# Gated recurrent mixer, biased attention and routed experts with modulated norms

A Trainium2 kernel in Tile, and a series of changes to it. Each change is traced through the code, then its result is given.

The kernel runs a recurrent mixer block, dense up and down blocks, 16-head attention with a bias, and eight routed experts, in that order, on one core. Weights stream through single-slot pools that `Weights` and `Tiles` hand on, and most large products are three matmuls on float32r high and low parts. The Tensor engine accumulates in eight one-bank PSUM tiles; the Scalar and Vector engines empty them into SBUF, and the Pool engine takes part of the elementwise work. The framework derives the semaphores from the accesses to each tile, while `MIXER`, `STEPS` and the `manual_schedule` blocks fix the order of issue.

## The inputs

The reference program's inputs, by name, type and shape:

~~~text
x: float32 [1, 256, 1024]
c: float32 [1, 1024]
ctx: float32 [1, 256, 1024]
c_ctx: float32 [1024]
ada_w: float32 [2, 1024, 6144]
ada_b: float32 [2, 6144]
norm_g: float32 [2, 2, 1024]
rg_w_in: float32 [1, 1024, 2048]
rg_conv_w: float32 [1, 4, 1024]
rg_conv_b: float32 [1, 1024]
rg_wa: float32 [1, 2, 4, 256, 256]
rg_ba: float32 [1, 2, 1024]
rg_wi: float32 [1, 2, 4, 256, 256]
rg_bi: float32 [1, 2, 1024]
rg_lambda: float32 [1, 2, 1024]
rg_w_out: float32 [1, 1024, 1024]
na_w_qkv: float32 [1, 1024, 3072]
na_q_g: float32 [1, 64]
na_k_g: float32 [1, 64]
na_rpb: float32 [1, 16, 15, 31]
na_w_o: float32 [1, 1024, 1024]
ft_w_out: float32 [0, 1024, 1024]
ffn_w_gu: float32 [1, 1024, 7168]
ffn_w_down: float32 [1, 3584, 1024]
moe_router: float32 [1, 1024, 8]
moe_w_gu: float32 [1, 8, 1024, 7168]
moe_w_down: float32 [1, 8, 3584, 1024]
~~~

## The kernel

This version passes the check below. Parts that the changes do not touch are left out, as marked.

~~~python
from contextlib import ExitStack
from functools import partial
import numpy as np
import concourse.bass as bass
import concourse.tile as tile
from concourse import bacc as _bacc
from concourse import mybir
from concourse.bass import ds
from concourse.bass_utils import run_bass_kernel_spmd
F32 = mybir.dt.float32
F32R = mybir.dt.float32r
I32 = mybir.dt.int32
AF = mybir.ActivationFunctionType
OP = mybir.AluOpType
AX = mybir.AxisListType
PSUM = bass.MemoryType.PSUM
P = 128
D = 1024
KT = D // P
T = 256
NT = 2 * T
FF = 3584
FT = FF // P
NE = 8
HEADS = 16
EPS = 1e-6
BIG = 4096.0
C_ADAB, C_G, C_CW, C_CB, C_BA, C_BI, C_LAM, C_QG, C_KG, C_EPS = 0, 96, 128, 160, 168, 184, 200, 216, 217, 218
C_SEL2, C_SEL8 = 219, 223
C_LT = 231
C_SLOT = C_LT + 64
NCOL = C_SLOT + 4
MIXER = (
    "gz.0. conv.5. gz.1. ada.0. in.6. in.7. ada.1. conv.1. gelu.0. conv.2. gelu.1. conv.0. ada.2. "
    "conv.4. decay.0. conv.6. gate.0. gate.2. conv.7. gate.1. sig.0. gate.3. coef.0. sig.2. ada.3. ada.4. "
    "w.0.pd coef.2. one.2. conv.3. sig.1. ada.5. sig.3. ada.6. one.0. coef.1. gz.2. sqrt.2. ada.7. x.0. sqrt.0. "
    "scan.0.d coef.3. gz.3. x.2. gate.4. one.3. gate.6. gate.5. gelu.2. w.5.ap one.1. sqrt.3. sqrt.1. gelu.3. "
    "gate.7. ada.8. gz.4. scan.3.d gz.5. sig.5. sig.4. scan.2.d sig.6. sig.7. coef.5. gate.8. "
    "scan.1.d coef.6. gate.9. gated.0.add coef.7. gate.10. gate.11. gated.1.ppd x.1. coef.4. one.5. gelu.5. one.7. gelu.4. "
    "ada.9. one.4. sqrt.5. one.6. sqrt.6. scan.5.d sqrt.7. scan.7.p scan.6.d sqrt.4. sig.9. sig.10. sig.8. "
    "scan.4.d sig.11. coef.11. coef.10. ada.10. gated.2.ppd gated.3.apd ada.11. coef.9. one.10. one.11. coef.8. one.9. "
    "sqrt.10. sqrt.11. gate.12. one.8. gate.14. sqrt.9. sqrt.8. gate.13. gate.15. scan.11.d sig.15. sig.12. w.8.pd sig.14. "
    "scan.9.p sig.13. scan.8.p scan.10.p coef.12. gated.5.pdd gated.4.ppd w.9.ad gz.6. coef.14. mod.1. gz.7. coef.13. "
    "one.14. one.12. coef.15. po.0. one.13. gelu.6. x.5. one.15. sqrt.12. sqrt.13. po.1. sqrt.14. scan.12.d po.2. scan.14.d "
    "mod.0. po.3. sqrt.15. po.4. w.10.ad scan.13.p po.5. gelu.7. scan.15.p x.7. gated.6.adp gated.7.adp x.4. x.6. po.6. "
    "w.1.pd po.7. x.3.")
NPO = 1
STEPS = [('operands', 4), ('score', 3), ('maxima', 3), ('exps', 2), ('turned', 1), ('values', 0), ('values_split', -1),
         ('normed', 2), ('turned_split', 1), ('scaled', 2)]
NW, NU, NM, NR, LEAD = 7, 45, 8, 7, 3
UP_PIECES, DOWN_PIECES = ((4, 4), (8,), (8,), (4,)), (5, 5, 4)
G = 32
NG = P // G
def ADAS(i):
    return (i > 0) + (i == 27)
class Cut:
    def __init__(self, parts):
        self.parts = parts
    def __getitem__(self, at):
        o = at[1].start or 0
        return self.parts[o // 512][:, o % 512:at[1].stop - o // 512 * 512]
class Weights:
    def __init__(self, nc, raw, hi, plan, q, split):
        self.nc, self.raw, self.hi, self.plan, self.q, self.split = nc, list(raw), hi, plan, q, split
        self.i = self.dma = self.spl = 0
# ... lines 66 to 68 left out
    def _dma(self):
        while self.raw and self.dma < self.end:
            key, src, width, split = self.plan[self.dma]
            pool = self.raw.pop(0)
            r = pool.tile([P, 2048], F32, name="raw", tag="w")
            if self.dma:
                self.q.dma_start(r[:, :width], src)
            else:
                self.first_halves = [(r[:, h:h + width // 2], src[:, h:h + width // 2]) for h in (0, width // 2)]
            self.t[self.dma] = [r, None, None, pool]
            self.dma += 1
        if self.dma == len(self.plan):
            self.after.free += self.raw
            self.raw = []
            self.after.load()
    def _split(self, n):
        self._dma()
        while self.spl < min(n, self.dma):
            key, src, width, split = self.plan[self.spl]
            if split:
                t = self.t[self.spl]
                if split == "cut":
                    t[1], t[2] = (Cut([self.part("w", F32R) for _ in range(4)]) for _ in range(2))
                    for j in range(0, 2048, 512):
                        s = slice(j, j + 512)
                        self.nc.scalar.activation(t[1][:, s], t[0][:, s], AF.Copy)
                        self.nc.vector.tensor_tensor(t[2][:, s], t[0][:, s], t[1][:, s].bitcast(F32), op=OP.subtract)
                    self.raw.append(t[3])
                    self.spl += 1
                    self._dma()
                    continue
                self.in_two()()
                continue
            self.spl += 1
            self._dma()
    def in_two(self, how=None, lazy=False):
        self._dma()
        assert self.spl < self.dma
        key, src, width, split = self.plan[self.spl]
        t = self.t[self.spl]
        hi = self.hi.tile([P, 2048], F32R, name="whi", tag="w")
        pool = self.spare.pop(0)
        lo = pool.tile([P, 2048], F32R, name="wlo", tag="w")
        pieces = 2 if self.spl >= self.fine else 1
        cuts = [slice(i * width // pieces, (i + 1) * width // pieces) for i in range(pieces)]
        def high(part=None):
            for s in cuts if part is None else cuts[part:part + 1]:
                if how and how[0] == "p":
                    self.nc.gpsimd.tensor_scalar(hi[:, s], t[0][:, s], 1.0, 0.0, op0=OP.mult, op1=OP.add)
                else:
                    self.nc.scalar.activation(hi[:, s], t[0][:, s], AF.Copy)
        eng = self.nc.gpsimd if split == "pool" or how and how[1] == "p" else self.nc.vector
        def rest(part=None):
            for s in cuts if part is None else cuts[part:part + 1]:
                eng.tensor_tensor(lo[:, s], t[0][:, s], hi[:, s].bitcast(F32), op=OP.subtract)
            if part == 0:
                return
            self.spare.append(t[3])
            t[1:] = hi, lo, pool
            self.spl += 1
            self._dma()
        if lazy:
            return high, rest
        high()
        return rest
    def split_next(self, how=None):
        self._dma()
        while self.spl < self.dma and not self.plan[self.spl][3]:
            self.spl += 1
# ... lines 138 to 140 left out
            self.in_two(how)()
        else:
            self._split(self.spl + 1)
    def get(self, key, hold=False):
        i = self.i
        assert self.plan[i][0] == key, (self.plan[i][0], key)
        self.raw += self.whole
        self.whole = []
        self._split(i + self.split)
        while self.spl <= i:
            if self.plan[self.spl][3]:
                self.split_next("ad")
            else:
                self.spl += 1
        assert i < self.spl and i < self.dma
        self.i += 1
        r, hi, lo, pool = self.t.pop(i)
        w = self.plan[i][2]
        if self.plan[i][3] == "cut":
            return hi, lo
        if self.plan[i][3]:
            self.raw.append(pool)
            return hi[:, :w], lo[:, :w]
        if hold:
            return r[:, :w], pool
        self.whole = [pool]
        return r[:, :w]
class Tiles:
    def __init__(self, nc, free, plan, q):
        self.nc, self.free, self.plan, self.q = nc, list(free), plan, q
        self.i = self.dma = 0
        self.t, self.held = {}, []
    def load(self):
        while self.free and self.dma < len(self.plan):
            pool = self.free.pop(0)
            r = pool.tile([P, 2048], F32, name="raw", tag="w")
            self.q.dma_start(r, self.plan[self.dma][1])
            self.t[self.dma] = r, pool
            self.dma += 1
    def get(self, key):
        assert self.plan[self.i][0] == key and self.i < self.dma, (self.i, self.dma)
        r, pool = self.t.pop(self.i)
        self.held.append(pool)
        self.i += 1
        return r
    def release(self):
        self.free += self.held
        self.held = []
        self.load()
def build(tc, a, out):
    nc = tc.nc
    MIXER_STEPS = []
# ... lines 193 to 195 left out
    with tc.tile_pool(name="k", bufs=1) as kp, \
            tc.tile_pool(name="hi", bufs=2) as hip, \
            tc.tile_pool(name="sm", bufs=4) as sp, tc.tile_pool(name="xp", bufs=4) as xp, tc.tile_pool(name="xq", bufs=1) as xq, tc.tile_pool(name="ps", bufs=8, space=PSUM) as pp, ExitStack() as steady, ExitStack() as stack:
        wp = [steady.enter_context(tc.tile_pool(name=f"w{i}", bufs=1)) for i in range(NW)]
        up = stack.enter_context(tc.tile_pool(name="u", bufs=NU))
        def X(name, dt=F32):
            t = xp.tile([P, 512], dt, name=name, tag="x")
            return t
        eights = {}
        def X8(name, k, pool=xq, dt=F32):
            if k < 4:
                return X(name, dt)
            if name not in eights:
                eights[name] = [pool.tile([P, 2048], dt, name=name, tag="w"), 4]
            t = eights[name]
            t[1] -= 1
            if not t[1]:
                del eights[name]
            return t[0][:, (k - 4) * 512:(k - 3) * 512]
        def U(name, dt=F32):
            nonlocal up
            t = up.tile([P, 512], dt, name=name, tag="u")
            return t
        def PS(name):
            t = pp.tile([P, 512], F32, name=name, tag="p")
            return t
        def small(name, shape, dt=F32):
            t = sp.tile(shape, dt, name=name)
            return t
        act, tt, stt, ts = nc.scalar.activation, nc.vector.tensor_tensor, nc.vector.scalar_tensor_tensor, nc.vector.tensor_scalar
        mm = nc.tensor.matmul
        def mm3(ps, wl, wr, first, last):
            (lh, ll), (rh, rl) = wl, wr
            mm(ps, lhsT=lh, rhs=rh, start=first, stop=False)
            mm(ps, lhsT=lh, rhs=rl, start=False, stop=False)
            mm(ps, lhsT=ll, rhs=rh, start=False, stop=last)
        def pool_copy(out, x):
            return nc.gpsimd.tensor_scalar(out, x, 1.0, 0.0, op0=OP.mult, op1=OP.add)
        def split_lo(lo, x, hi):
            tt(lo, x, hi.bitcast(F32), op=OP.subtract)
        cols = kp.tile([P, NCOL], F32, name="cols")
        cst = kp.tile([P, 4, P], F32, name="cst")
        ones, ident, tri, iota = (cst[:, i] for i in range(4))
        cT = kp.tile([P, KT, 2], F32, name="cT")
        cz = kp.tile([P, KT, 32], F32, name="cz")
        mod = kp.tile([P, 2, 6, KT, 2], F32, name="mod")
        A = kp.tile([P, 4, KT, 2], F32, name="A")
        rt = kp.tile([P, KT, NE], F32, name="rt")
        zp = [kp.tile([P, 2, T + 4], F32, name=f"zp{i}", tag=f"s{i}") for i in range(2)]
        qz = [kp.tile([P, 2, T], F32R, name=f"qz{i}", tag=f"s{i + 2}") for i in range(2)]
        def col(i, n=1):
            return cols[:, i:i + n]
        plan = []
        def add(key, src, width=2048, split=True):
            plan.append((key, src, width, split))
        for q in range(4):
            add("xz", a["w_xz"][q], 1536)
        for what, n, how in MIXER_STEPS:
            if what == "in" and n == 6:
                add("xz", a["w_xzb"])
            elif what == "ada":
                add("ada0c", a["ada0c"][n], split=False)
            elif what == "gate" and n % 4 == 0:
                add(what, a["w_gate"][n // 4], split=False)
            elif what == "gz" and n % 2 == 0:
                add(what, a["w_gz"][n // 2])
        for i in range(4):
            add("wout", a["w_out"][i])
        order = []
        for q in range(4):
            for i in range(7):
                order.append(("up", 7 * q + i))
                if i == 0 and q:
                    order.append(("down", q - 1))
        order.append(("down", 3))
        left = list(range(28))
        for what, i in order:
# ... lines 273 to 294 left out
        M = Tiles(nc, [], plan2, nc.sync)
        W = Weights(nc, wp, hip, plan, nc.sync, 2)
# ... lines 297 to 329 left out
        adab = col(C_ADAB, 96).rearrange("p (l c f) -> p l c f", l=2, c=6)
        def ada_dve(raw, l, c, f, vs):
            for v in vs:
                acc = small("acc", [P, 1])
# ... lines 334 to 337 left out
                nc.vector.tensor_tensor_reduce(scr, raw[:, 512:], scb[:, v, 512:], 1.0, acc,
                                               op0=OP.mult, op1=OP.add, accum_out=mod[:, l, c, f, v:v + 1])
        def set_A(n, f0, f1, vs=slice(0, 2)):
            l, i = divmod(n, 2)
            nv = vs.stop - vs.start
            g = cols[:, C_G + n * KT + f0:C_G + n * KT + f1].unsqueeze(2).to_broadcast([P, f1 - f0, nv])
            stt(A[:, n, f0:f1, vs], mod[:, l, 3 * i + 1, f0:f1, vs], 1.0, g, op0=OP.add, op1=OP.mult)
        class Norm:
# ... lines 346 to 354 left out
            def add(self, k, xk, vs=None):
                vs = vs or self.vs
                sq = self.sum if k == 0 and self.sum is not None else U("sq")
                for h, xv in self._cut(xk, vs):
                    act(sq[:, h], xv, AF.Square)
                t = slice(vs[0] * T, (vs[-1] + 1) * T)
                if k == 0:
                    self.sum = sq
                else:
                    tt(self.sum[:, t], self.sum[:, t], sq[:, t], op=OP.add)
# ... lines 365 to 368 left out
            def factors(self, s=None, vs=None):
# ... lines 370 to 376 left out
                nc.vector.reciprocal(s[:, b], s[:, b])
            def turned(self, vs=None):
                vs = vs or self.vs
                self.r = self.r if self.r is not None else PS("rstd")
# ... lines 381 to 399 left out
        HALF = [slice(0, T), slice(T, NT)]
        def boundary(w2, hk, nk, done, nrm, xs, key):
            wn = []
            def old(v, m, ks):
                if ks[0] == 0:
                    po[v, m] = PS("po")
# ... lines 406 to 449 left out
        LAT = slice(T, NT)
# ... lines 451 to 485 left out
        for k in range(KT):
# ... lines 487 to 493 left out
            for f in range(6):
# ... lines 495 to 498 left out
                if f == 3 and k in (1, 3, 5):
                    W._split(W.i + 1)
                mm3(pz[f], [w[:, o + f * P:o + f * P + P] for w in wz], h0[k], k == 0, k == 7)
        W.fine = len(plan)
        qg8 = kp.tile([P, 1], F32, name="qg8")
        ts(qg8, col(C_QG), 0.125, None, op0=OP.mult)
        W.split = 2
        del x
        for i in range(2):
            nc.vector.memset(qz[i].bitcast(F32), 0.0)
        c4 = kp.tile([P, 16], F32, name="c4")
        cm8 = kp.tile([P, 16], F32, name="cm8")
        z, gl, ys, wg, wz, ri, ada_ps, po = {}, {}, {}, {}, {}, {}, {}, {}
        x = {}
        W.split = 0
        def two_parts(name, src, how):
            hi = U(name + "hi", F32R)
            lo = U(name + "lo", F32R)
            if how[0] == "p":
                pool_copy(hi, src)
            else:
                act(hi, src, AF.Copy)
            (nc.gpsimd if how[1] == "p" else nc.vector).tensor_tensor(lo, src, hi.bitcast(F32), op=OP.subtract)
            return hi, lo
        def do_w(n, how):
            W.split_next(how)
        def do_in(f, how):
# ... lines 526 to 532 left out
            del wz[f]
        def do_decay(n, how):
            lam = col(C_LAM, 16)
            y0, y1, y2 = (small(f"sp{i}", [P, 16]) for i in range(3))
# ... lines 537 to 549 left out
            ts(cm8, y2, -8.0, None, op0=OP.mult)
        def do_conv(f, how):
            b = zp[f % 2]
            act(b[:, :, 2:T + 2], pz[f].rearrange("p (s t) -> p s t", s=2), AF.Copy)
            pz[f] = None
            t = X8("z", f)
            tv = t.rearrange("p (s t) -> p s t", s=2)
            act(tv, b[:, :, 0:T], AF.Identity, bias=col(C_CB + f), scale=col(C_CW + f))
            for j in range(1, 4):
                stt(tv, b[:, :, j:j + T], col(C_CW + j * KT + f), tv, op0=OP.mult, op1=OP.add)
            z[f] = t
        def do_gz(f, how):
            if f % 2 == 0:
                wz[f] = wz[f + 1] = W.get("gz")
            ps = PS("pgz")
            for k in range(KT):
                o = k * 256 + f % 2 * P
                mm3(ps, [w[:, o:o + P] for w in wz[f]], h0[k], k == 0, k == KT - 1)
            gl[f] = ps
            del wz[f]
        def do_gelu(f, how):
            t = U("gl")
            act(t, gl[f], AF.Gelu_apprx_tanh)
            gl[f] = t
        def do_gate(i, how):
            n, d, m = i // 4, i // 2 % 2, i % 2
            if i % 4 == 0:
                w, held = W.get("gate", True)
                wg[n] = w.rearrange("p (d g k m) -> p d g k m", d=2, g=2, k=2), held
            for g in range(2):
                ps = PS("pg")
                for k in range(2):
                    mm(ps, lhsT=wg[n][0][:, d, g, k, m * P:(m + 1) * P], rhs=z[2 * n + k], start=k == 0, stop=k == 1)
                ri[i, g] = ps
            if i % 4 == 3:
                W.raw.append(wg.pop(n)[1])
                W._dma()
        def do_sig(i, how):
            n, d, m = i // 4, i // 2 % 2, i % 2
            for g in range(2):
                t = U("ri")
                act(t, ri[i, g], AF.Sigmoid, bias=col((C_BI if g else C_BA) + d * KT + 2 * n + m))
                ri[i, g] = t
        def do_coef(i, how):
            n, d, m = i // 4, i // 2 % 2, i % 2
            e, r = ri[i, 0], ri[i, 1]
            nc.gpsimd.tensor_tensor(r, r, z[2 * n + m], op=OP.mult)
            t = U("th")
            c = d * KT + 2 * n + m
# ... lines 599 to 606 left out
        def do_sqrt(i, how):
            e = ri[i, 0]
            act(e, e, AF.Sqrt, scale=-1.0)
# ... lines 610 to 647 left out
        def do_mod(g, how):
# ... lines 649 to 659 left out
            for c in range(nc_):
                for h in range(2):
                    tt(mod[:, 0, 2 + 2 * g + c, 4 * h:4 * h + 4], pv[:, c, h],
                       adab[:, 0, 2 + 2 * g + c, 4 * h:4 * h + 4].unsqueeze(2).to_broadcast([P, 4, 2]), op=OP.add)
        def do_po(k, how):
            for j in range(NPO):
                if k == 0:
                    wz["po", j] = W.get("wout")
                for m in range(2):
                    if k == 0:
                        po[2 * j + m] = PS("po")
                    o = k * 256 + m * P
                    mm3(po[2 * j + m], [w[:, o:o + P] for w in wz["po", j]], ys[k], k == 0, k == KT - 1)
        steps = dict(w=do_w, decay=do_decay, conv=do_conv, gz=do_gz, gelu=do_gelu, gate=do_gate, sig=do_sig, coef=do_coef,
                     one=do_one, sqrt=do_sqrt, scan=do_scan, gated=do_gated, x=do_x, ada=do_ada, mod=do_mod, po=do_po)
        steps["in"] = do_in
        needs = {"sqrt": ["one"], "scan": ["sqrt"], "coef": ["sig", "decay"], "one": ["coef"], "gelu": ["gz"], "sig": ["gate"]}
        done = set()
        for what, n, how in MIXER_STEPS:
            for w in needs.get(what, []):
                assert (w, 0 if w == "decay" else n) in done
            if what in ("po", "ada") and n % 8:
                assert (what, n - 1) in done
            if what == "mod":
                assert ("ada", 4 * n + 7) in done
            if what == "gated":
                assert ("gelu", n) in done
                for d in range(2):
                    assert ("scan", 4 * (n // 2) + 2 * d + n % 2) in done
            done.add((what, n))
            steps[what](n, how)
        scb = kp.tile([P, 2, D], F32, name="scb", tag="scb")
        nc.gpsimd.dma_start(scb, bass.AP(tensor=a["c2"].tensor, offset=a["c2"].offset, ap=[[0, P], [D, 2], [1, D]]))
        nc.gpsimd.dma_start(rt, a["router"])
        set_A(1, 0, KT)
        started.close()
        del h0, z, gl, ri, wg, wz, pz
        def residual(xk, ps, l, c, k, vs=(0, 1)):
            for v in vs:
                h = slice(v * T, (v + 1) * T)
                stt(xk[:, h], ps[:, h], mod[:, l, c, k, v:v + 1], xk[:, h], op0=OP.mult, op1=OP.add)
        turning = ExitStack()
        turning.enter_context(tc.manual_schedule())
        nrm = Norm(1)
        W.split = 2
        for d in range(6):
            if d // 2 < NPO:
                ps = po.pop(d)
            else:
                if d % 2 == 0:
# ... lines 710 to 717 left out
        def wout_done(d, ps, v):
            residual(x[d], ps, 0, 2, d, (v,))
            nrm.add(d, x[d], (v,))
# ... lines 721 to 734 left out
        for what, i in order:
# ... lines 736 to 761 left out
            else:
                if i == 3:
                    nrm = Norm(2)
                    xl = kp.tile([P, KT, T], F32, name="xl", tag="scb")
# ... lines 766 to 802 left out
        def sel(i, f):
            return sels[2 * i + f // 4][:, f % 4 * P:(f % 4 + 1) * P]
# ... lines 805 to 813 left out
            def rest():
                for i in range(2):
                    mm(ps[:, :n], lhsT=sel(0, f), rhs=two[i][:, :n], start=f + i == 0, stop=f + i == KT)
# ... lines 817 to 822 left out
        def normalize(f, x, g, two, n):
            ps = PS("pb")
            for i in range(2):
                mm(ps[:, :n], lhsT=sel(1, f), rhs=two[i][:, :n], start=i == 0, stop=i == 1)
            stt(x, x, g, ps[:, :n], op0=OP.mult, op1=OP.mult)
# ... lines 828 to 864 left out
        def finish_norms(step):
            nonlocal rq
            if step == 0:
                while late:
                    late.pop(0)()
                rq = factors(psq, T)
            for f in (2 * step, 2 * step + 1):
                if step < 2:
                    normalize(4 + f, kraw[4 + f], col(C_KG), rk, NT)
                else:
                    normalize(f - 4, qraw[f - 4], qg8, rq, T)
        rq = None
        ks, biases, scores, probs, pts, vs, os_ = {}, {}, {}, {}, {}, [[None] * 2 for _ in range(4)], {}
        def operands(h):
            p, e = divmod(h, 2)
            r0 = 64 * e
            bias = U("bias")
            nc.sync.dma_start(bias, a["bias"][h])
            biases[h] = bias
            if e == 0:
                hi = U("khi", F32R)
                lo = U("klo", F32R)
                act(hi, kraw[p], AF.Copy)
                nc.gpsimd.tensor_tensor(lo, kraw[p], hi.bitcast(F32), op=OP.subtract)
                ks[p] = hi, lo
                kraw[p] = None
            if h == 14:
                W.raw.append(xq)
                W._dma()
            qh, ql = qz[e][:, 0], qz[e][:, 1]
            act(qh[r0:r0 + 64], qraw[p][r0:r0 + 64], AF.Copy)
            nc.gpsimd.tensor_tensor(ql[r0:r0 + 64], qraw[p][r0:r0 + 64], qh[r0:r0 + 64].bitcast(F32), op=OP.subtract)
        def score(h):
            p, e = divmod(h, 2)
            qh, ql = qz[e][:, 0], qz[e][:, 1]
            scores[h] = []
            for qt in range(2):
                q = slice(qt * P, (qt + 1) * P)
                ps = PS("ps")
                mm3(ps, (qh[:, q], ql[:, q]), ks[p], True, True)
                scores[h].append((ps, U("pt"), small("st", [P, 8])))
            if e == 1:
                del ks[p]
        def maxima(h):
            bias = biases.pop(h)
            for qt, (ps, pt, st) in enumerate(scores[h]):
                nc.vector.tensor_reduce(st[:, 0:1], ps[:, :T], axis=AX.X, op=OP.max)
                nc.vector.tensor_tensor_reduce(ps[:, T:], ps[:, T:], bias[:, qt * T:(qt + 1) * T], 1.0, st[:, 0:1],
                                               op0=OP.add, op1=OP.max, accum_out=st[:, 1:2])
                ts(st[:, 2:3], st[:, 1:2], -1.0, None, op0=OP.mult)
        def exps(h):
            for ps, pt, st in scores[h]:
                act(pt, ps, AF.Exp, bias=st[:, 2:3], accum_out=st[:, 3:4])
        def normed(h):
            probs[h] = []
            for ps, pt, st in scores.pop(h):
                nc.vector.reciprocal(st[:, 4:5], st[:, 3:4])
                probs[h].append((pt, st))
        def scaled(h):
            for pt, st in probs[h]:
                nc.gpsimd.tensor_scalar(pt, pt, st[:, 4:5], 0.0, op0=OP.mult, op1=OP.add)
        def turned(h):
            pr = probs.pop(h)
            ps = [PS("ptt") for _ in range(2)]
            for qt in range(2):
                for t in range(4):
                    o = t % 2 * T + qt * P
                    nc.tensor.transpose(ps[t // 2][:, o:o + P], pr[qt][0][:, t * P:(t + 1) * P], ident)
            pts[h] = ps
        def turned_split(h):
            for j in range(2):
                ps = pts[h][j]
                hi = U("pthi", F32R)
                lo = U("ptlo", F32R)
                act(hi, ps, AF.Copy)
                split_lo(lo, ps, hi)
                pts[h][j] = hi, lo
        pos_ = {}
        def values(h):
            p = h // 2
            pt = pts.pop(h)
            po = PS("po")
            for t in range(4):
                v = [w[:, (p % 4) * P:(p % 4 + 1) * P] for w in vs[t][p // 4]]
                mm3(po[:, :T], v, [w[:, (t % 2) * T:(t % 2 + 1) * T] for w in pt[t // 2]], t == 0, t == 3)
            pos_[h] = po
        def values_split(h):
            p, e = divmod(h, 2)
            r0 = 64 * e
            po = pos_.pop(h)
            if e == 0:
                os_[p] = X8("ot", p, lent, F32R)
            ot = os_[p]
            act(ot[r0:r0 + 64, :T], po[r0:r0 + 64, :T], AF.Copy)
            split_lo(ot[r0:r0 + 64, T:], po[r0:r0 + 64, :T], ot[r0:r0 + 64, :T])
        def step(i):
            for f, d in STEPS:
                if 0 <= i + d < HEADS and (early is False or d > 1):
                    locals_[f](i + d)
        locals_ = dict(operands=operands, score=score, maxima=maxima, exps=exps, turned=turned, turned_split=turned_split,
                       values=values, values_split=values_split, normed=normed, scaled=scaled)
        early = True
        for c in range(2):
            pv = [PS("pv") for _ in range(4)]
            for kh in range(2):
                w2 = W.get("wv")
                if c and kh:
                    lent = W.raw.pop()
                for t in range(4):
                    for kk in range(4):
                        k = 4 * kh + kk
                        mm3(pv[t], [h[:, t * P:(t + 1) * P] for h in hs[k]], [w[:, kk * 512:(kk + 1) * 512] for w in w2],
                            k == 0, k == KT - 1)
                    if c == 0 and 4 * kh + t < 6:
                        finish_norms(4 * kh + t)
                if c == 0 and kh == 0:
                    cb = kp.tile([P, NE], F32, name="cb")
                    pb = PS("pb")
                    for k in range(KT):
                        mm(pb[:, :NE], lhsT=mod[:, 1, 3, k, 1:2].to_broadcast([P, P]), rhs=rt[:, k], start=k == 0, stop=k == KT - 1)
                    nc.vector.tensor_copy(cb, pb[:, :NE])
                if c == 0 and kh == 1:
                    for i in range(-6, -4 + LEAD):
                        step(i)
            for t in range(4):
                hi = U("vhi", F32R)
                lo = U("vlo", F32R)
                act(hi, pv[t], AF.Copy)
                split_lo(lo, pv[t], hi)
                vs[t][c] = hi, lo
        del hs, pv
        early = False
        with tc.manual_schedule():
            for i in range(-4 + LEAD, HEADS + 3):
                step(i)
        del vs, kraw, qraw
        stack.close()
        up = stack.enter_context(tc.tile_pool(name="m", bufs=NM, reuse_waits="tile"))
        M.free += [stack.enter_context(tc.tile_pool(name=f"m{i}", bufs=1, reuse_waits="tile")) for i in range(NR)]
        otp = stack.enter_context(tc.tile_pool(name="ot", bufs=1, reuse_waits="tile"))
        mtp = stack.enter_context(tc.tile_pool(name="mt", bufs=1, reuse_waits="tile"))
        W.split = 1
        stack.enter_context(tc.manual_schedule())
        exact = U("exact", F32R)
        onesr, trir = exact[:, :P], exact[:, P:2 * P]
        act(onesr, ones, AF.Copy)
        act(trir, tri, AF.Copy)
        ht = [[kp.tile([P, 512], F32, name="ht", tag=f"s{2 * q + h}") for h in range(2)] for q in range(2)]
        nrm = Norm(3, (1,))
        pl = [PS("pl") for _ in range(2)]
        def project(d, w2):
            ps = PS("po")
            for k in range(KT):
                o = k * 256 + (d % 2) * P
# ... lines 1019 to 1026 left out
        def logits(d, t):
            for q in range(2):
                mm(pl[q][:, :NE], lhsT=t[:, q * P:(q + 1) * P], rhs=rt[:, d], start=d == 0, stop=d == KT - 1)
# ... lines 1030 to 1035 left out
        rs = kp.tile([P, 4], F32, name="rs")
# ... lines 1037 to 1054 left out
        lg = kp.tile([P, 2, NE], F32, name="lg")
        for q in range(2):
            stt(lg[:, q], pl[q][:, :NE], rs[:, 2 + q:3 + q], cb, op0=OP.mult, op1=OP.add)
        gates = kp.tile([P, 2, NE], F32, name="gates")
        pos = kp.tile([P, 2, NE], F32, name="pos")
        sel = kp.tile([P, 2 * NE], F32R, name="sel")
# ... lines 1061 to 1087 left out
        ng = kp.tile([P, NE], F32, name="ng")
        ngi = kp.tile([P, NE], I32, name="ngi")
# ... lines 1090 to 1093 left out
        mosti = kp.tile([P, 1], I32, name="mosti")
# ... lines 1095 to 1102 left out
        def onehots(pos_e):
            oh = U("oh")
            for q in range(2):
                ts(oh[:, q * P:(q + 1) * P], iota, pos_e[:, q:q + 1], rs[:, 2 + q:3 + q], op0=OP.is_equal, op1=OP.mult)
            return oh
        def gather(oh, h):
            ps = PS("pgx")
            for k in range(4):
                for q in range(2):
                    mm(ps[:, k * P:(k + 1) * P], lhsT=ht[q][h][:, k * P:(k + 1) * P],
                       rhs=oh[:, q * P:(q + 1) * P], start=q == 0, stop=q == 1)
            xg = X("xg")
            for k in range(4):
                o, b = slice(k * P, (k + 1) * P), mod[:, 1, 3, 4 * h + k, 1:2]
                if k % 2:
                    act(xg[:, o], ps[:, o], AF.Identity, bias=b)
                else:
                    ts(xg[:, o], ps[:, o], b, None, op0=OP.add)
            return xg
        def way_back(pos_e, gate_e):
            ps = PS("pw")
            for i, v in enumerate((pos_e, gate_e)):
                for q in range(2):
                    nc.tensor.transpose(ps[:, i * T + q * P:i * T + (q + 1) * P], v[:, q:q + 1].to_broadcast([P, P]), ident)
            oht = otp.tile([P, NG * T], F32R, name="oht")
            gs = small("gs", [P, NG])
            scr = U("scr")
            for g in range(NG):
                o = oht[:, g * T:(g + 1) * T]
                ts(o, ps[:, :T], col(C_SLOT + g), None, op0=OP.is_equal)
                nc.vector.tensor_tensor_reduce(scr[:, :T], ps[:, T:], o.bitcast(F32), 1.0, 0.0, op0=OP.mult, op1=OP.add,
                                               accum_out=gs[:, g:g + 1])
            return oht, gs
        def up_jobs(ps, xg, w, c, i, g):
            n = 512 if c < 3 else T
            for k in (i,) if c < 3 else (2 * i, 2 * i + 1):
                for q in range(4):
                    o = 0 if c < 3 else (k % 2) * D
                    mm(ps[g][G * q:G * (q + 1), :n], lhsT=xg[k // 4][:, (k % 4) * P + g * G:(k % 4) * P + (g + 1) * G],
                       rhs=w[:, o + q * n:o + (q + 1) * n], start=k == 0, stop=k == KT - 1, tile_position=(0, G * q),
                       skip_group_check=True)
        def down_jobs(ps, w, i, g):
            for j in range(2):
                for h in range(2):
                    q = 2 * h + j
                    mm(ps[g][G * q:G * (q + 1)], lhsT=mt[:, (g * FT + 2 * i + j) * G:(g * FT + 2 * i + j + 1) * G],
                       rhs=w[:, j * D + h * 512:j * D + (h + 1) * 512], start=i == 0, stop=i == FT // 2 - 1,
                       tile_position=(0, G * q), skip_group_check=True)
        def groups(n, job):
            def more(g):
                if n is None:
                    rest(g)
                else:
                    with tc.If(n >= g):
                        rest(g)
            def rest(g):
                job(g)
                if g + 1 < NG:
                    more(g + 1)
            more(1)
        def banks(name):
            ps = [PS(name) for _ in range(NG)]
            for g in range(1, NG):
                nc.vector.memset(ps[g], 0.0)
            return ps
        def hidden(ps, c):
            s = []
            n = T if c < 3 else P
            for g in range(NG):
                if g % 2 == 0:
                    s2 = U("ms")
                o = s2[:, g % 2 * T:g % 2 * T + n]
                act(o, ps[g][:, :n], AF.Silu)
                tt(o, o, ps[g][:, n:2 * n], op=OP.mult)
                s.append(o)
            return s
        def turn(s, c):
            n = 2 if c < 3 else 1
            for g2 in range(2):
                ps = PS("pt")
                for g in (2 * g2, 2 * g2 + 1):
                    for b in range(n):
                        nc.tensor.transpose(ps[:, g % 2 * T + b * P:g % 2 * T + (b + 1) * P], s[g][:, b * P:(b + 1) * P], ident)
                o = mt.rearrange("p (g t) -> p g t", g=NG)[:, 2 * g2:2 * g2 + 2, c * T:c * T + n * P]
                i = ps.rearrange("p (g t) -> p g t", g=2)[:, :, :n * P]
                if g2:
                    act(o, i, AF.Copy)
                else:
                    nc.vector.tensor_copy(o, i)
        def combine(py, back):
            ps = [PS("pc") for _ in range(4)]
            for g in range(NG):
                hi, lo = U("yhi", F32R), U("ylo", F32R)
                act(hi, py[g], AF.Copy, scale=back[1][:, g:g + 1])
                stt(lo, py[g], back[1][:, g:g + 1], hi.bitcast(F32), op0=OP.mult, op1=OP.subtract)
                for m in range(4):
                    for v in (hi, lo):
                        for h in range(2):
                            r = slice(64 * h, 64 * (h + 1))
                            mm(ps[2 * h + m // 2][:, m % 2 * T:(m % 2 + 1) * T], lhsT=v[r, m * P:(m + 1) * P],
                               rhs=back[0][r, g * T:(g + 1) * T], start=g == 0 and m % 2 == 0 and v is hi,
                               stop=g == NG - 1 and v is lo, tile_position=(64 * h, 0), skip_group_check=True)
            for b in range(4):
                for m in range(2):
                    k = 2 * b + m
                    stt(xl[:, k], ps[b][:, m * T:(m + 1) * T], mod[:, 1, 5, k, 1:2], xl[:, k], op0=OP.mult, op1=OP.add)
        mt = mtp.tile([P, NG * FT * G], F32, name="mt")
        def expert(tiles, xg, n, between):
            s = None
            def pieces(c, sizes, key, job):
                i = 0
                for size in sizes:
                    ws = []
                    for _ in range(size):
                        ws.append((i, tiles.get(key)))
                        job(*ws[-1], 0)
                        if i == 2 and s:
                            turn(s, c - 1)
                        between(c, i)
                        i += 1
                    groups(n, lambda g: [job(*w, g) for w in ws])
                    tiles.release()
            for c, sizes in enumerate(UP_PIECES):
                ps = banks("pu")
                pieces(c, sizes, "mup", lambda i, w, g: up_jobs(ps, xg, w, c, i, g))
                s = hidden(ps, c)
            py = banks("py")
            pieces(4, DOWN_PIECES, "mdown", lambda i, w, g: down_jobs(py, w, i, g))
            return py
        xg = [gather(onehots(pos[:, :, 0]), 0), None]
        xg[1] = gather(onehots(pos[:, :, 0]), 1)
        gates_and_most()
        done = None
        for e in range(NE):
            n = nc.tensor.value_load(ngi[0:1, e:e + 1], min_val=0, max_val=NG - 1)
            back, xg2, oh = [], [], []
            def between(c, i):
                nonlocal done
                if (c, i) == (0, 4) and done:
                    combine(*done)
                    done = None
                if (c, i) == (1, 4):
                    back.extend(way_back(pos[:, :, e], gates[:, :, e]))
                if e + 1 < NE and (c, i) == (4, 4):
                    oh.append(onehots(pos[:, :, e + 1]))
                if e + 1 < NE and c == 4 and i in (8, 10):
                    xg2.append(gather(oh[0], i // 2 - 4))
            done = expert(M, xg, n, between), back
            xg = xg2
        combine(*done)
        for k in range(KT):
            nc.sync.dma_start(out[:, k], xl[:, k])
        assert W.i == len(plan) and M.i == len(plan2)
        done = None
        n_most = nc.values_load(mosti[0:1, 0:1], min_val=0, max_val=T)
        with tc.If(n_most > P):
            with tc.For_i(0, NE, 1) as e:
                pe, ge = small("sp0", [P, 2]), small("sp1", [P, 2])
                nc.vector.tensor_copy(pe, pos[:, :, ds(e, 1)].rearrange("p q o -> p (q o)"))
                nc.vector.tensor_copy(ge, gates[:, :, ds(e, 1)].rearrange("p q o -> p (q o)"))
# ... lines 1263 to 1265 left out
                V = Tiles(nc, M.free, sub, nc.sync)
# ... lines 1267 to 1273 left out
def a_lt(cols, n):
    return cols[:, C_LT:C_LT + n * n].rearrange("p (e o) -> p e o", e=n)
def add_expert(add, up, down, e):
    for i in range(28):
        add("mup", up[e, i].rearrange("o p n -> (o p) n"))
    for i in range(14):
        add("mdown", down[e, i].rearrange("o p n -> (o p) n"))
SHAPES = {
# ... lines 1282 to 1288 left out
def _rows(w):
    k, n = w.shape
    return w.reshape(k // P, P, n).transpose(1, 0, 2)
def _pairs(w, step=256):
    r = _rows(w)
    k, n = r.shape[1:]
    return r.reshape(P, k, n // step, step).transpose(2, 0, 1, 3).reshape(n // step, P, k * step)
def _cols(v):
    return v.reshape(-1, v.shape[-1] // P, P).transpose(2, 0, 1).reshape(P, -1)
# ... lines 1298 to 1308 left out
def _layout(x, c, ctx, c_ctx, ada_w, ada_b, norm_g, rg_w_in, rg_conv_w, rg_conv_b, rg_wa, rg_ba, rg_wi, rg_bi, rg_lambda,
# ... lines 1310 to 1321 left out
    lt = np.tile(np.tril(np.ones((NE, NE), f), -1).reshape(1, -1), (P, 1))
    o["cols"] = np.concatenate([
        _cols(ada_b), _cols(norm_g.reshape(4, D)), _cols(rg_conv_w[0]), _cols(rg_conv_b), _cols(rg_ba[0]), _cols(rg_bi[0]),
        _cols(rg_lambda[0]), np.tile(na_q_g[0], 2)[:, None], np.tile(na_k_g[0], 2)[:, None], np.full((P, 1), EPS, f),
        sel2, sel8, lt, (np.arange(P) % G).astype(f)[:, None] + G * np.arange(NG, dtype=f)[None]], 1)
    i = np.arange(P)
    o["cst"] = np.stack([np.ones((P, P), f), np.eye(P, dtype=f), (i[:, None] < i[None]).astype(f),
                         np.tile(i.astype(f), (P, 1))], 1)
# ... lines 1330 to 1363 left out
def program():
    nc = _bacc.Bacc("TRN2", target_bir_lowering=False, num_devices=1)
    a = {n: nc.dram_tensor(n, s, F32, kind="ExternalInput").ap() for n, s in SHAPES.items()}
    out = nc.dram_tensor("out", (P, KT, T), F32, kind="ExternalOutput").ap()
# ... lines 1368 to 1381 left out
~~~

## The check

Each version is built for the chip and then run in the instruction-level simulator with its race detector on. The run must end, and the outputs must be finite and agree with the reference within bounds. A version can fail by a data race (a PSUM bank conflict among them), a semaphore race, a deadlock, NaN or inf, wrong values, a read of memory that it has not written, or a refusal by the build. The simulator fills memory that was never written with NaN and refuses most reads of bytes that still belong to an earlier tile. Tile gives a tile its slot at its first write; tiles of one tag take their slots in the order in which the code first writes them, while other ready work may be reordered; a deadlock over slots is found when the kernel is built.

## Change 1, to the kernel above

This one passes the check and is taken as given; a later change starts from it.

~~~diff
--- before.py
+++ after.py
@@ -999,10 +999,10 @@
                 step(i)
         del vs, kraw, qraw
         stack.close()
-        up = stack.enter_context(tc.tile_pool(name="m", bufs=NM, reuse_waits="tile"))
-        M.free += [stack.enter_context(tc.tile_pool(name=f"m{i}", bufs=1, reuse_waits="tile")) for i in range(NR)]
-        otp = stack.enter_context(tc.tile_pool(name="ot", bufs=1, reuse_waits="tile"))
-        mtp = stack.enter_context(tc.tile_pool(name="mt", bufs=1, reuse_waits="tile"))
+        up = stack.enter_context(tc.tile_pool(name="m", bufs=NM))
+        M.free += [stack.enter_context(tc.tile_pool(name=f"m{i}", bufs=1)) for i in range(NR)]
+        otp = stack.enter_context(tc.tile_pool(name="ot", bufs=2))
+        mtp = stack.enter_context(tc.tile_pool(name="mt", bufs=1))
         W.split = 1
         stack.enter_context(tc.manual_schedule())
         exact = U("exact", F32R)
~~~

## Change 2, to the kernel above

~~~diff
--- before.py
+++ after.py
@@ -46,7 +46,7 @@
     "w.1.pd po.7. x.3.")
 NPO = 1
 STEPS = [('operands', 4), ('score', 3), ('maxima', 3), ('exps', 2), ('turned', 1), ('values', 0), ('values_split', -1),
-         ('normed', 2), ('turned_split', 1), ('scaled', 2)]
+         ('normed', 2), ('turned_copy', 1), ('scaled', 2)]
 NW, NU, NM, NR, LEAD = 7, 45, 8, 7, 3
 UP_PIECES, DOWN_PIECES = ((4, 4), (8,), (8,), (4,)), (5, 5, 4)
 G = 32
@@ -504,8 +504,6 @@
         ts(qg8, col(C_QG), 0.125, None, op0=OP.mult)
         W.split = 2
         del x
-        for i in range(2):
-            nc.vector.memset(qz[i].bitcast(F32), 0.0)
         c4 = kp.tile([P, 16], F32, name="c4")
         cm8 = kp.tile([P, 16], F32, name="cm8")
         z, gl, ys, wg, wz, ri, ada_ps, po = {}, {}, {}, {}, {}, {}, {}, {}
@@ -874,37 +872,25 @@
                 else:
                     normalize(f - 4, qraw[f - 4], qg8, rq, T)
         rq = None
-        ks, biases, scores, probs, pts, vs, os_ = {}, {}, {}, {}, {}, [[None] * 2 for _ in range(4)], {}
+        biases, scores, probs, pts, vs, os_ = {}, {}, {}, {}, [[None] * 2 for _ in range(4)], {}
         def operands(h):
-            p, e = divmod(h, 2)
-            r0 = 64 * e
-            bias = U("bias")
-            nc.sync.dma_start(bias, a["bias"][h])
-            biases[h] = bias
-            if e == 0:
-                hi = U("khi", F32R)
-                lo = U("klo", F32R)
-                act(hi, kraw[p], AF.Copy)
-                nc.gpsimd.tensor_tensor(lo, kraw[p], hi.bitcast(F32), op=OP.subtract)
-                ks[p] = hi, lo
-                kraw[p] = None
+            biases[h] = U("bias")
+            nc.sync.dma_start(biases[h], a["bias"][h])
+        def score(h):
+            if h % 2:
+                return
+            p = h // 2
+            for i in (h, h + 1):
+                scores[i] = [(PS("ps"), U("pt"), small("st", [P, 8])) for _ in range(2)]
+            for qt in range(2):
+                for e in range(2):
+                    r = slice(64 * e, 64 * e + 64)
+                    mm(scores[h + e][qt][0], lhsT=qraw[p][r, qt * P:(qt + 1) * P], rhs=kraw[p][r], start=True, stop=True,
+                       tile_position=(64 * e, 0))
+            kraw[p] = qraw[p] = None
             if h == 14:
                 W.raw.append(xq)
                 W._dma()
-            qh, ql = qz[e][:, 0], qz[e][:, 1]
-            act(qh[r0:r0 + 64], qraw[p][r0:r0 + 64], AF.Copy)
-            nc.gpsimd.tensor_tensor(ql[r0:r0 + 64], qraw[p][r0:r0 + 64], qh[r0:r0 + 64].bitcast(F32), op=OP.subtract)
-        def score(h):
-            p, e = divmod(h, 2)
-            qh, ql = qz[e][:, 0], qz[e][:, 1]
-            scores[h] = []
-            for qt in range(2):
-                q = slice(qt * P, (qt + 1) * P)
-                ps = PS("ps")
-                mm3(ps, (qh[:, q], ql[:, q]), ks[p], True, True)
-                scores[h].append((ps, U("pt"), small("st", [P, 8])))
-            if e == 1:
-                del ks[p]
         def maxima(h):
             bias = biases.pop(h)
             for qt, (ps, pt, st) in enumerate(scores[h]):
@@ -931,37 +917,37 @@
                     o = t % 2 * T + qt * P
                     nc.tensor.transpose(ps[t // 2][:, o:o + P], pr[qt][0][:, t * P:(t + 1) * P], ident)
             pts[h] = ps
-        def turned_split(h):
+        def turned_copy(h):
             for j in range(2):
-                ps = pts[h][j]
-                hi = U("pthi", F32R)
-                lo = U("ptlo", F32R)
-                act(hi, ps, AF.Copy)
-                split_lo(lo, ps, hi)
-                pts[h][j] = hi, lo
+                t = U("ptc")
+                act(t, pts[h][j], AF.Copy)
+                pts[h][j] = t
         pos_ = {}
         def values(h):
+            if h % 2 == 0:
+                return
             p = h // 2
-            pt = pts.pop(h)
+            pt = [pts.pop(h - 1), pts.pop(h)]
             po = PS("po")
             for t in range(4):
-                v = [w[:, (p % 4) * P:(p % 4 + 1) * P] for w in vs[t][p // 4]]
-                mm3(po[:, :T], v, [w[:, (t % 2) * T:(t % 2 + 1) * T] for w in pt[t // 2]], t == 0, t == 3)
+                for e in range(2):
+                    c = p % 4 * P + 64 * e
+                    mm(po[64 * e:64 * e + 64, :T], lhsT=vs[t][p // 4][:, c:c + 64], rhs=pt[e][t // 2][:, t % 2 * T:(t % 2 + 1) * T],
+                       start=t == 0, stop=t == 3, tile_position=(0, 64 * e), skip_group_check=True)
             pos_[h] = po
         def values_split(h):
-            p, e = divmod(h, 2)
-            r0 = 64 * e
+            if h % 2 == 0:
+                return
+            p = h // 2
             po = pos_.pop(h)
-            if e == 0:
-                os_[p] = X8("ot", p, lent, F32R)
-            ot = os_[p]
-            act(ot[r0:r0 + 64, :T], po[r0:r0 + 64, :T], AF.Copy)
-            split_lo(ot[r0:r0 + 64, T:], po[r0:r0 + 64, :T], ot[r0:r0 + 64, :T])
+            ot = os_[p] = X8("ot", p, lent, F32R)
+            act(ot[:, :T], po[:, :T], AF.Copy)
+            split_lo(ot[:, T:], po[:, :T], ot[:, :T])
         def step(i):
             for f, d in STEPS:
-                if 0 <= i + d < HEADS and (early is False or d > 1):
+                if 0 <= i + d < HEADS and (early is False or d > 2):
                     locals_[f](i + d)
-        locals_ = dict(operands=operands, score=score, maxima=maxima, exps=exps, turned=turned, turned_split=turned_split,
+        locals_ = dict(operands=operands, score=score, maxima=maxima, exps=exps, turned=turned, turned_copy=turned_copy,
                        values=values, values_split=values_split, normed=normed, scaled=scaled)
         early = True
         for c in range(2):
@@ -987,11 +973,11 @@
                     for i in range(-6, -4 + LEAD):
                         step(i)
             for t in range(4):
-                hi = U("vhi", F32R)
-                lo = U("vlo", F32R)
-                act(hi, pv[t], AF.Copy)
-                split_lo(lo, pv[t], hi)
-                vs[t][c] = hi, lo
+                vs[t][c] = U("v")
+                act(vs[t][c], pv[t], AF.Copy)
+            if c == 0:
+                for f in exps, normed, scaled:
+                    f(0)
         del hs, pv
         early = False
         with tc.manual_schedule():
~~~

The change computes attention scores and values in single fp32 products on 64-row and 64-column array tiles, handles heads in pairs, and drops the `qz` operands with their memset. Two things are to be checked: whether the eight slots of `ps` suffice when `score` takes four at once, and whether every stage of each head runs once, after the stage that feeds it.

`pp` has eight one-bank slots. An odd step i enters with two `ps` banks, those of head i + 2. `score(i + 3)` makes six, `exps(i + 2)` returns two, `turned(i + 1)` takes two and `values(i)` one: seven. An even step enters with four `ps` and one `po`; `exps` returns two before `turned` takes two. Earlier, four `pv` and the four `ps` of heads 0 and 1 make eight; the copies into `vs[t][0]` and `exps(0)` return six before `c` = 1 takes four. Each score has its own bank. The two `start` matmuls on `po` write different quadrants, and the Trainium skill, "PSUM — Partial Sum Buffer", limits the clearing to the quadrants written.

The early steps −6 to −2 admit only d > 2: `operands` 0–2, `score` 0–1, `maxima` 0–1. Then `exps`, `normed` and `scaled` run for head 0. Step −1 continues with `operands(3)`, `score(2)`, `maxima(2)`, `exps(1)` and `turned(0)`. An even `score` serves h + 1 one step before its `maxima`; an odd `values` pops two heads already passed through `turned_copy`. No stage repeats, and `qz` has no reader left.

Verdict: it passes the check.

Result: the version passed the check.

## Change 3, on top of change 1

~~~diff
--- before.py
+++ after.py
@@ -1209,25 +1209,29 @@
         mt = mtp.tile([P, NG * FT * G], F32, name="mt")
         def expert(tiles, xg, n, between):
             s = None
-            def pieces(c, sizes, key, job):
-                i = 0
-                for size in sizes:
-                    ws = []
-                    for _ in range(size):
-                        ws.append((i, tiles.get(key)))
-                        job(*ws[-1], 0)
-                        if i == 2 and s:
-                            turn(s, c - 1)
-                        between(c, i)
-                        i += 1
-                    groups(n, lambda g: [job(*w, g) for w in ws])
-                    tiles.release()
-            for c, sizes in enumerate(UP_PIECES):
+            for c in range(4):
                 ps = banks("pu")
-                pieces(c, sizes, "mup", lambda i, w, g: up_jobs(ps, xg, w, c, i, g))
+                ups = []
+                for i in range(8 if c < 3 else 4):
+                    ups.append(tiles.get("mup"))
+                    up_jobs(ps, xg, ups[i], c, i, 0)
+                    if i == 2 and s:
+                        turn(s, c - 1)
+                    between(c, i)
+                groups(n, lambda g: [up_jobs(ps, xg, w, c, i, g) for i, w in enumerate(ups)])
+                tiles.release()
                 s = hidden(ps, c)
             py = banks("py")
-            pieces(4, DOWN_PIECES, "mdown", lambda i, w, g: down_jobs(py, w, i, g))
+            for c in range(2):
+                downs = []
+                for i in range(7):
+                    downs.append(tiles.get("mdown"))
+                    down_jobs(py, downs[i], 7 * c + i, 0)
+                    if (c, i) == (0, 2):
+                        turn(s, 3)
+                    between(4 + c, i)
+                groups(n, lambda g: [down_jobs(py, w, 7 * c + i, g) for i, w in enumerate(downs)])
+                tiles.release()
             return py
         xg = [gather(onehots(pos[:, :, 0]), 0), None]
         xg[1] = gather(onehots(pos[:, :, 0]), 1)
@@ -1245,8 +1249,8 @@
                     back.extend(way_back(pos[:, :, e], gates[:, :, e]))
                 if e + 1 < NE and (c, i) == (4, 4):
                     oh.append(onehots(pos[:, :, e + 1]))
-                if e + 1 < NE and c == 4 and i in (8, 10):
-                    xg2.append(gather(oh[0], i // 2 - 4))
+                if e + 1 < NE and c == 5 and i in (1, 3):
+                    xg2.append(gather(oh[0], i // 2))
             done = expert(M, xg, n, between), back
             xg = xg2
         combine(*done)
~~~

The change replaces `pieces` in `expert` by two written-out loops that release the weight tiles once per up block and once per seven down tiles. Two things are to be checked: whether `M` has loaded all eight tiles that the first up block takes before a release, and whether `down_jobs` covers each index from 0 to 13 once for every group.

`M.free` gains the seven `m{i}` pools without a load. The last `W.get` follows that line and runs `_dma` with `self.dma == len(self.plan)`, which adds W's free pools and calls `self.after.load()`. In the version it starts from, `UP_PIECES` holds `(8,)`, so a piece there takes eight tiles under `assert ... self.i < self.dma` with no release between; `M` therefore owns at least eight pools. Neither `expert` nor any other printed line adds one after that load, so all of them are loaded before the first up block. Each later block begins after a `tiles.release()` that reloads everything held while the plan lasts, and takes at most eight. The `groups` readers stand before that release, so each reload waits on earlier work.

The down loop calls `down_jobs` with `7 * c + i`, c in 0–1 and i in 0–6: 0 to 13, once each for g = 0. The lambda repeats the same seven indices for g = 1 to 3 while `c` still has its value. `start` falls on 0 and `stop` on `FT // 2 - 1` = 13. `turn(s, 3)` at (0, 2) fills the columns of `mt` that indices 12 and 13 read. `gather` at i = 1 and 3 gets 0 and 1.

Verdict: it passes the check.

Result: the version passed the check.

## Change 4, to the kernel above

~~~diff
--- before.py
+++ after.py
@@ -504,11 +504,9 @@
         ts(qg8, col(C_QG), 0.125, None, op0=OP.mult)
         W.split = 2
         del x
-        for i in range(2):
-            nc.vector.memset(qz[i].bitcast(F32), 0.0)
         c4 = kp.tile([P, 16], F32, name="c4")
         cm8 = kp.tile([P, 16], F32, name="cm8")
-        z, gl, ys, wg, wz, ri, ada_ps, po = {}, {}, {}, {}, {}, {}, {}, {}
+        z, zs, gl, ys, wg, wz, ri, ada_ps, po = {}, {}, {}, {}, {}, {}, {}, {}, {}
         x = {}
         W.split = 0
         def two_parts(name, src, how):
@@ -558,6 +556,8 @@
             for j in range(1, 4):
                 stt(tv, b[:, :, j:j + T], col(C_CW + j * KT + f), tv, op0=OP.mult, op1=OP.add)
             z[f] = t
+        def do_zs(f, how):
+            zs[f] = two_parts("z", z[f], how)
         def do_gz(f, how):
             if f % 2 == 0:
                 wz[f] = wz[f + 1] = W.get("gz")
~~~

The change removes the memset of both `qz` tiles and adds a dictionary `zs` with a function `do_zs` that fills it. Two things are to be checked: whether `do_zs` and `zs` leave the instructions of the existing mixer steps as they were, and whether every partition of `qz[0]` and `qz[1]` that `score` reads has been written by then with the value the product needs.

`MIXER` names no `zs` step, and `steps` has no entry for it. `do_zs` is defined and never called, and `zs` stays an empty dictionary. No slot of `U` and no instruction of the mixer changes.

`qz[0]` and `qz[1]` have the tags `s2` and `s3`; `zp` uses `s0` and `s1`, so no earlier tile has filled their bytes. With the memset gone, the printed writes are those of `operands(h)`: the copy and the subtraction into rows `r0:r0 + 64`, with `r0 = 64 * e`. `qz[0]` thus gets partitions 0–63 and never 64–127; `qz[1]` gets only 64–127.

In the early loop, step −4 runs `operands(0)`. Step −3 runs `operands(1)` and then `score(0)`. Its first matmul has `lhsT` = `qh[:, q]`, all 128 partitions of `qz[0]`, of which 64 were never written. The read breaks there. `qz[1]` has the same gap, but `score(1)` comes a step later. A chip would be harmed too: rows 64–127 of `ks[0]` hold the other head's keys, which only zeros keep out of the sum.

Verdict: it reads memory that it has not written, or goes out of bounds.

Result: the version read memory that it had not written, or went out of bounds.

~~~text
RuntimeError: Attempt to read data for sbuf tensor qz0_106 (id: 15) accessed memory that's partially uninitialized
~~~
